# A change to a kernel

A Trainium2 kernel in raw Bass. Each change is traced through the code before it is run; then its result is given, and at the end why.

## The inputs

From the reference program:

~~~python
D_MODEL = 1024
BATCH = 1
SEQ = 256
DEPTH = 1
HEAD_DIM = 64
N_Q_HEADS = 8
N_KV_HEADS = 2
Q_PER_KV = N_Q_HEADS // N_KV_HEADS
ATTN_WIDTH = N_Q_HEADS * HEAD_DIM
KV_WIDTH = N_KV_HEADS * HEAD_DIM
WINDOW = 128
ATTN_BLOCK = WINDOW
ROPE_THETA = 10000.0
CONV_WIDTH = D_MODEL - ATTN_WIDTH
CONV_K = 3
IN_PROJ_WIDTH = ATTN_WIDTH + 2 * KV_WIDTH + 3 * CONV_WIDTH
SPLITS = (ATTN_WIDTH, ATTN_WIDTH + KV_WIDTH, ATTN_WIDTH + 2 * KV_WIDTH,
          ATTN_WIDTH + 2 * KV_WIDTH + CONV_WIDTH, ATTN_WIDTH + 2 * KV_WIDTH + 2 * CONV_WIDTH)
PEER_HEADS = 8
PEER_KEYS = 128
PEER_EXPERTS = PEER_KEYS * PEER_KEYS
PEER_TOPK = 16
PEER_QDIM = 256
PEER_HALF = PEER_QDIM // 2
PEER_CHUNK = 128
N_MOD = 6
EPS = 1e-6
NEG = -1e30
N_META = 16
S5_WIDTH = D_MODEL // 2
S5_GROUP = 16
S5_GROUPS = S5_WIDTH // S5_GROUP
S5_STATE = 64
DT_MIN = 1e-3
DT_MAX = 1e-1
M_HEADS = 4
M_DK = D_MODEL // 8
M_DV = D_MODEL // 4
M_QK_WIDTH = M_HEADS * M_DK
M_V_WIDTH = M_HEADS * M_DV
M_CHUNK = 64
def setup_inputs(seed=0):
    out = dict(first_inputs(seed))
    for name, value in second_inputs(seed + 1).items():
        if name != "x":
            out[name + "_2"] = value
    return out
def setup_inputs(seed=0):
    import zlib
    import numpy as np
    out = dict(_drawn_inputs(seed))
    spreads = {}
    factors = {'norm1_g': 6.857,
     'q_norm_g': 8.0,
     'k_norm_g': 8.0,
     'sinks': 64.0,
     'attn_out_g': 8.0,
     'conv_out_g': 8.0,
     'norm2_g': 8.0,
     'peer_wq': 3.906,
     'peer_subkeys': 3.933,
     'peer_u': 4.337,
     'peer_v': 3.873,
     'qk_conv_b_2': 8.0,
     's5_lambda_re_2': 64.0,
     's5_lambda_im_2': 58.248,
     's5_log_dt_2': 60.952,
     's5_b_re_2': 64.0,
     's5_b_im_2': 64.0,
     's5_c_re_2': 64.0,
     's5_c_im_2': 64.0,
     'm_norm_g_2': 7.803,
     'ln1_b_2': 2.681,
     'b_up_2': 4.607,
     'ln2_b_2': 2.759}
    for name, (base, spread) in spreads.items():
        noise = np.random.default_rng([zlib.crc32(name.encode()), seed]).standard_normal(out[name].shape)
        drawn = base * np.exp(spread * noise) if base else spread * noise
        out[name] = __import__('jax').numpy.asarray(drawn.astype(out[name].dtype))
    for name, factor in factors.items():
        out[name] = (out[name] * factor).astype(out[name].dtype)
    return out
~~~

## The kernel

This version passes the check below. Parts that the changes do not touch are left out, as marked.

~~~python
from contextlib import ExitStack
import math
import numpy as np
import concourse.bass as bass
from concourse import mybir
ALU = mybir.AluOpType
ACT = mybir.ActivationFunctionType
F32 = mybir.dt.float32
U32 = mybir.dt.uint32
I32 = mybir.dt.int32
X = mybir.AxisListType.X
P = 128
D = 1024
KD = D // P
SEQ = 256
TT = SEQ // P
META = 16
LEN = META + SEQ
HD = 64
NQ, NKV = 8, 2
QPK = NQ // NKV
AW = NQ * HD
QKW = (NQ + NKV) * HD
CW = D - AW
CT = CW // P
# ... lines 26 to 29 left out
HEADS, KEYS, TOPK = 8, 128, 16
# ... lines 31 to 33 left out
MH, DK, DV = 4, 128, 256
# ... lines 35 to 37 left out
TWO_PI = 2.0 * math.pi
C1 = 6.28125
# ... lines 40 to 46 stand in the diff
NU = 5
NV = 7
ACC = 4
ROUTE = 2 * TOPK
EXPERTS = HEADS * TOPK
H2_BANK = (6, 0)
SUM_BANK = 2
WQB_AT = {2 * _i: _i for _i in range(8)}
WQ_AT = {17: 8, 20: 9, 23: 10, 26: 11, 36: 12, 39: 13, 42: 14, 45: 15}
SCORE_AT = {15: [(0, 1), (1, 1)], 28: [(2, 0), (2, 1)], 47: [(3, 0), (3, 1)]}
ADA_AT = {52: 10, 56: 11}
PACK = [("c", KD), ("conv_w", 3 * CT), ("conv_g", CT), ("b_uqk", 12), ("qk_w", 32), ("qk_b", 8),
        ("lam_re", SI), ("lam_im", SI), ("s5_d", 4), ("b_up", FF // P)]
PACK_AT, PACK_W = {}, 0
for _name, _w in PACK:
    PACK_AT[_name] = (PACK_W, PACK_W + _w)
# ... lines 63 to 84 stand in the diff
    ada(10, 12)
    by_tile = [(nm + str(t), m) for t in range(TT) for nm in ("u", "q2", "k2") for m in range(4)]
    for nm, c in (("u", U0), ("q2", Q0), ("k2", K0)):
# ... lines 88 to 90 left out
    for nm, c in (("o2", O0), ("gs", GS0), ("gm", GM0)):
# ... lines 92 to 97 left out
    for n in range(2):
        add("wo", "w_o_2", 512 * n, 512, gs=[("wo", TT * n + t) for t in range(TT)])
    for n in range(8):
# ... lines 101 to 109 stand in the diff
NARROW = {("wq", _i): (0, 1) for _i in range(8, HP)}
NARROW.update({("wqb", _i): (0, 1) for _i in range(8)})
# ... lines 112 to 114 left out
GROUP_BANK, GROUP_USE = {}, {}
# ... lines 116 to 125 left out
def build(nc, T, out):
    with ExitStack() as ctx:
        def sb(name, shape, dt=F32):
            return ctx.enter_context(nc.sbuf_tensor(name, shape, dt))
        def sem(name):
            return ctx.enter_context(nc.semaphore(name))
# ... lines 132 to 136 left out
        ring = sb("weight_ring", [P, RING, CHUNK])
        xres = sb("xres", [P, TT, D])
        featT = sb("featT", [P, KD, LEN])
        hbuf = sb("hbuf", [P, TT, D])
        modr = sb("modr", [P, 6 * D])
        wk = sb("work", [P, 8704])
        G = sb("gathered", [P, GW * D])
        vec = sb("vectors", [P, 4 * D])
        pack = sb("pack", [P, PACK_W])
        ident = sb("ident", [P, P])
# ... lines 147 to 155 left out
        uT = sb("uT", [P, 4, LEN])
# ... lines 157 to 170 left out
        col2 = sb("mlstm_cols", [P, 52])
        psum = ctx.enter_context(nc.psum_tensor("psum", [P, 8, 512], F32))
        def pk(name):
            a, b = PACK_AT[name]
            return pack[:, a:b]
        qkv = G[:, 1024:2560].rearrange("p (t n) -> p t n", t=TT)
        qkr = G[:, 2560:3840].rearrange("p (t n) -> p t n", t=TT)
        S = G[:, 3840:4864].rearrange("p (j k) -> p j k", j=QPK)
        pT = G[:, 4864:5888].rearrange("p (b j q) -> p b j q", b=2, j=QPK)
# ... lines 180 to 186 stand in the diff
        junk_a = wk[:, 1280:2304]
        junk_x = wk[:, 2048:3072].rearrange("p (s n) -> p s n", s=2)
        junk_n2 = wk[:, 3072:4096]
        ada_part = vec[:, 2816:3840].rearrange("p (s n) -> p s n", s=2)
        rp = wk[:, 2304:3584].rearrange("p (n a b) -> p n a b", n=2, b=HD // 2)
        A1, A2, attn_g = vec[:, 0:D], vec[:, D:2 * D], vec[:, 2 * D:2 * D + AW]
        qg, kg = vec[:, 2560:2624], vec[:, 2624:2688]
        sinks = vec[:, 2688:2696]
        shift1, scale1, gate1, shift2, scale2, gate2 = (modr[:, D * i:D * (i + 1)] for i in range(6))
# ... lines 196 to 203 left out
        top = rt[:, 1728:1760].rearrange("p (h k) -> p h k", h=2)
# ... lines 205 to 209 left out
        sc = wk[:, 0:4096].rearrange("p (t b a k) -> p t b a k", t=TT, b=4, a=4)
# ... lines 211 to 239 left out
        gs = G[:, 5132:7180].rearrange("p (t n) -> p t n", t=TT)
# ... lines 241 to 246 left out
        PT = wk[:, 0:3072].rearrange("p (b h n) -> p b h n", b=3, h=MH)
        hm = wk[:, 3072:5120].rearrange("p (t n) -> p t n", t=TT)
        tmp2 = wk[:, 5120:7168].rearrange("p (t n) -> p t n", t=TT)
        ffT = wk[:, 0:8192].rearrange("p (k n) -> p k n", k=FF // P)
        m_norm, ln1_g, ln1_b = vec[:, 0:D], vec[:, D:2 * D], vec[:, 2 * D:3 * D]
        ln2_g, ln2_b = modr[:, 0:D], modr[:, D:2 * D]
        fin = G[:, 0:2048].rearrange("p (t n) -> p t n", t=TT)
        ring_full = [sem(f"ring_full{i}") for i in range(RING)]
        bank_full = [sem(f"bank_full{i}") for i in range(8)]
        bank_free = [sem(f"bank_free{i}") for i in range(8)]
        turned = sem("turned")
        turn_read = sem("turn_read")
        u_full = [sem(f"u_full{i}") for i in range(NU)]
        v_full = [sem(f"v_full{i}") for i in range(NV)]
        S_ = {}
        def flag(name):
            if name not in S_:
                S_[name] = sem(name)
            return S_[name]
        def group_wait(eng, name, i):
            g = (name, i)
            eng.wait_ge(bank_full[GROUP_BANK[g]], GROUP_USE[g] + 1)
        def bank_of(name, i):
            return psum[:, GROUP_BANK[(name, i)], :]
        def read_out(ins, name, i):
            ins.then_inc(bank_free[GROUP_BANK[(name, i)]], 1)
        block = ctx.enter_context(nc.Block())
        ss, sd, rs = (st[:, 2 * i:2 * i + 2] for i in range(3))
        qss, qrs = st[:, 12:32], st[:, 32:52]
        rmax, esink, den4 = st[:, 52:56], st[:, 56:60], st[:, 60:64]
        c_act = st[:, 64:72]
        eps_c, ln_eps_c = st[:, 72:73], st[:, 73:74]
# ... lines 279 to 283 left out
        css = wk[:, 3584:3840]
        lr, th, thk, thc, mag, cosv, sinv, lbr, lbi, fr, fi, n2, ta, tb, ts_ = (
# ... lines 286 to 297 stand in the diff
        turns += [("ada", i, 0) for i in (10, 11)]
        turns += [("meta", 0, q) for q in range(2)]
# ... lines 300 to 303 left out
        for nm in ("hm", "mix", "hb"):
            turns += [(nm, t, q) for t in range(TT) for q in range(2)]
        turn_no = {u: n for n, u in enumerate(turns)}
        def turn_bank(*u):
            return psum[:, 4 + turn_no[u] % 2, :]
        def turn_wait(eng, *u):
            eng.wait_ge(turned, turn_no[u] + 1)
        def turn_read_wait(eng, *u):
            eng.wait_ge(turn_read, turn_no[u] + 1)
        def read_wait(eng, name, i):
            g = (name, i)
            eng.wait_ge(bank_free[GROUP_BANK[g]], GROUP_USE[g] + 1)
        def summed_wait(eng, t):
            eng.wait_ge(flag("expert_summed"), EXPERTS * (t + 1))
# ... lines 318 to 321 left out
        def rowvec(name, lo, hi):
            return T[name][lo:hi].partition_broadcast(P)
        @block.sync
        def _(sp):
            for c, (_, w, k0, kt, col, n) in enumerate(CHUNKS):
                if c >= RING:
                    name, i = LAST_USE.get(c - RING, ("down", 0))
                    if name == "ada":
                        turn_wait(sp, "ada", i, 0)
                    elif c - RING in LAST_USE:
# ... lines 332 to 341 stand in the diff
                        sp.dma_start(dst, rowvec(name, 0, D)).then_inc(flag("in_ln0"), 16)
                    sp.dma_start(xmeta, T["meta_tokens_2"]).then_inc(flag("in_ln0"), 16)
                    sp.dma_start(bc_raw, T["s5_bc"]).then_inc(flag("in_bc"), 16)
# ... lines 345 to 351 stand in the diff
                            flag("in_bias2"), 16)
            for t in range(TT):
                sp.wait_ge(flag("fin_ready"), t + 1)
                sp.dma_start(out[t * P:(t + 1) * P, :], fin[:, t, :]).then_inc(flag("stored"), 16)
            sp.wait_ge(flag("stored"), 16 * TT)
        @block.gpsimd
        def _(pool):
# ... lines 359 to 401 left out
            def gather_v(e):
                r, k, slot = e // ROUTE, e % ROUTE, e % NV
                if e >= NV:
                    pool.wait_ge(flag("expert_summed"), e - NV + 1)
                pool.indirect_dma_start(
                    v_rows[:, slot, :], None, T["peer_v"],
                    bass.IndirectOffsetOnAxis(ap=expert_idx[:, r % 2, k:k + 1], axis=0),
                ).then_inc(v_full[slot], 16)
# ... lines 410 to 414 left out
            for t in range(3):
                for n in range(2):
                    read_wait(pool, "v2", 3 * n + t)
# ... lines 418 to 422 left out
            for i, (nm, dst) in enumerate((("o2", otok), ("gs", gs), ("gm", gm))):
                for j in range(2 * TT):
                    read_wait(pool, nm, j)
# ... lines 426 to 435 left out
        def _(pe):
            used = [0]
            def begin_turn(*u):
                if turn_no[u] >= 2:
                    pe.wait_ge(turn_read, turn_no[u] - 1)
                return turn_bank(*u)
            def transpose_tile(name, t, src, rows_=P, ready=None):
                for q in range(2):
                    bank = begin_turn(name, t, q)
                    if ready and q == 0:
                        pe.wait_ge(*ready)
                    for j in range(4):
                        k = 4 * q + j
                        last = pe.transpose(bank[:, j * rows_:(j + 1) * rows_],
                                            src[:, k * P:(k + 1) * P], ident[0:rows_, 0:rows_])
                    last.then_inc(turned, 1)
            def next_chunk():
                c = used[0]
                used[0] += 1
                pe.wait_ge(ring_full[c % RING], 16 * (c // RING + 1))
                kt, n = CHUNKS[c][3], CHUNKS[c][5]
                return ring[:, c % RING, 0:kt * n].rearrange("p (k n) -> p k n", k=kt)
            def group(name, i, lhs, rhs, kt, m, n, mid=None):
                bank, use = GROUP_BANK[(name, i)], GROUP_USE[(name, i)]
                if use:
                    pe.wait_ge(bank_free[bank], use)
                for k in range(kt):
# ... lines 463 to 466 left out
                last.then_inc(bank_full[bank], 1)
            def by_token(name, i, t, w, src, n=512, col=0, kt=KD, base=0, m=P, mid=None):
                group(name, i, lambda k: src[:, k, base + t * P:base + t * P + m],
                      lambda k: w[:, k, col:col + n], kt, m, n, mid)
# ... lines 471 to 478 stand in the diff
                        k = 2 * j + c
                        last = pe.matmul(bank[32 * j:32 * j + 32, :],
                                         c_act[:, k:k + 1].broadcast_to([P, 32]),
                                         w[:, k, :], start=(c == 0), stop=(c == 1))
                last.then_inc(turned, 1)
            def ada_sum(i):
                turn_read_wait(pe, "ada", i, 0)
                group("ada", i, lambda k: quarter_rows[:, :], lambda k: ada_part[:, i % 2, :], 1, P, 512)
# ... lines 487 to 515 left out
            def first_chunk(name, ready, nm):
                w = next_chunk()
                transpose_tile(name, 0, hbuf[:, 0, :], ready=(flag(ready), 1))
                turn_read_wait(pe, name, 0, 1)
                for t in range(TT):
                    lo, hi = t * P, (t + 1) * P
                    for m in range(4):
                        bank, use = GROUP_BANK[(nm, m)], GROUP_USE[(nm, m)]
                        if t == 0:
                            pe.wait_ge(bank_free[bank], use)
# ... lines 526 to 530 left out
                        if t:
                            last.then_inc(bank_full[bank], 1)
# ... lines 533 to 564 stand in the diff
                    bank = begin_turn("P", t, 2 * s + b)
                    for j in range(QPK):
# ... lines 567 to 572 stand in the diff
                        last = pe.matmul(psum[:, 6, j * HD:(j + 1) * HD], pT[:, b, j, :],
# ... lines 574 to 611 stand in the diff
                for j in range(4):
                    last = pe.transpose(bank[:, j * P:(j + 1) * P], attn[:, t, j * P:(j + 1) * P],
                                        ident[:, :])
                last.then_inc(turned, 1)
            def score_step(b, t):
                bank = begin_turn("sc", t, b)
                for j in range(4):
                    last = pe.matmul(bank[:, j * KEYS:(j + 1) * KEYS],
                                     qpT[:, t, 4 * b + j, :], skT[:, 4 * b + j, :],
# ... lines 621 to 635 stand in the diff
            for a in range(4):
                by_feature("wqa", a, wq_w[0], a, 0, P)
            pe.wait_ge(flag("in_sk"), 16)
# ... lines 639 to 644 stand in the diff
                by_feature("wqa", a, wq_w[1], a % 4, 0, P)
            for a in range(4, 8):
                read_wait(pe, "wqa", a)
            score_step(1, 0)
            transpose_tile("h2", 1, hbuf[:, 1, :], ready=(flag("h2_ready"), 2))
            turn_read_wait(pe, "h2", 1, 1)
            def sum_expert(e):
# ... lines 652 to 658 left out
                mm.then_inc(flag("expert_summed"), 1)
            in2_chunks = {}
            def tile_columns(nm, t):
                if t == 0:
                    in2_chunks[nm] = next_chunk()
# ... lines 664 to 670 stand in the diff
                    a = WQB_AT[e]
# ... lines 672 to 677 left out
                for b, t in SCORE_AT.get(e, ()):
                    for a in range(4 * b, 4 * b + 4):
                        read_wait(pe, "wqb" if b < 2 else "wq", a)
# ... lines 681 to 686 left out
            for e in range(EXPERTS):
                sum_expert(EXPERTS + e)
                if e == 40:
                    transpose_tile("meta", 0, xmeta, rows_=META, ready=(flag("meta_ready"), 1))
                    transpose_tile("h0", 0, hbuf[:, 0, :], ready=(flag("h0_ready"), 1))
                    turn_read_wait(pe, "h0", 0, 1)
# ... lines 693 to 884 left out
        def _(act):
            def load(dst, src, name):
                act.dma_start(dst, src).then_inc(flag(name), 16)
# ... lines 888 to 896 left out
            act.activation(c_act, pk("c"), ACT.Silu).then_inc(flag("c_act"), 1)
            def root(dst, src, n, eps, name):
                act.activation(dst, src, ACT.Sqrt, scale=1.0 / n, bias=eps).then_inc(flag(name), 1)
            def row_root(src, t, scratch, n, name):
                act.activation(scratch, src, ACT.Square, accum_out=ss[:, t:t + 1])
                act.drain()
                root(sd[:, t:t + 1], ss[:, t:t + 1], n, eps_c, name)
                act.drain()
            def read_turn(dst, src, *u, func=None, **kw):
                turn_wait(act, *u)
                ins = act.activation(dst, src, func, **kw) if func else act.copy(dst, src)
                ins.then_inc(turn_read, 1)
            def read_ada(i):
                if i >= 2:
                    group_wait(act, "ada", i - 2)
                read_turn(ada_part[:, i % 2, :], turn_bank("ada", i, 0), "ada", i, 0)
            act.wait_ge(flag("in_x"), 16)
            act.wait_ge(flag("consts"), 1)
            for t in range(TT):
# ... lines 916 to 925 left out
            def read_group(dst, name, i, n=512, m=P, func=None, **kw):
                group_wait(act, name, i)
                src = bank_of(name, i)[0:m, 0:n]
                ins = act.activation(dst, src, func, **kw) if func else act.copy(dst, src)
# ... lines 930 to 935 stand in the diff
            load(skT, T["subkeys"], "in_sk")
# ... lines 937 to 957 stand in the diff
            def unit_exp(unit):
                nk = P * (unit // NKV + 1)
                act.wait_ge(flag("S_shifted"), unit + 1)
                act.activation(S[:, :, 0:nk], S[:, :, 0:nk], ACT.Exp)
                act.activation(esink, esink, ACT.Exp).then_inc(flag("exp_done"), 1)
            def read_unit(unit):
                t, s = unit // NKV, unit % NKV
                for b in range(t + 1):
# ... lines 966 to 992 stand in the diff
            def read_scores(b, t):
# ... lines 994 to 999 left out
            def read_queries(name, a, t):
# ... lines 1001 to 1010 stand in the diff
                read_queries("wqa", a, 0)
# ... lines 1012 to 1020 left out
            def weigh_expert(e):
# ... lines 1022 to 1027 left out
                act.activation(wgt[:, col:col + 1], gel[:, col:col + 1], ACT.Copy,
                               scale=expert_gate[:, r % 2, k:k + 1])
# ... lines 1030 to 1032 left out
                act.activation(diag[:, e % 8, :], ident[:, :], ACT.Copy,
                               scale=wgt[:, col:col + 1]).then_inc(flag("diag_full"), 1)
# ... lines 1035 to 1219 left out
        def _(dve):
            def tt(o, a, b, op):
                return dve.tensor_tensor(o, a, b, op)
# ... lines 1223 to 1226 left out
            def stt(o, a, s, b, op0=ALU.mult, op1=ALU.add):
                return dve.scalar_tensor_tensor(out=o, in0=a, scalar=s, in1=b, op0=op0, op1=op1)
# ... lines 1229 to 1261 left out
            def add_mod(i):
                group_wait(dve, "ada", i)
                if i == 0:
                    dve.wait_ge(flag("in_mod"), 16)
                if i == 4:
                    dve.wait_ge(flag("in_mod2"), 16)
                sl = modr[:, 512 * i:512 * (i + 1)]
                read_out(tt(sl, sl, bank_of("ada", i), ALU.add), "ada", i)
# ... lines 1270 to 1279 left out
            def modulated(t, gain, shift, name):
                stt(hbuf[:, t, :], xres[:, t, :], rs[:, t:t + 1], gain, ALU.mult, ALU.mult)
                dve.drain()
                tt(hbuf[:, t, :], hbuf[:, t, :], shift, ALU.add).then_inc(flag(name), 1)
# ... lines 1284 to 1305 stand in the diff
                dve.drain()
                tt(v[:, 0:NQ, :], v[:, 0:NQ, :], over(qg, 1, NQ), ALU.mult)
# ... lines 1308 to 1317 left out
                for lo, at, op in ((0, 0, ALU.subtract), (32, 10, ALU.add)):
                    a, b = (rp[:, i, at:at + NQ, :].rearrange("p (s j) d -> p s j d", s=NKV)
                            for i in range(2))
# ... lines 1321 to 1332 stand in the diff
            def convolve():
                w = pk("conv_w").rearrange("p (k m) -> p k m", k=3)
                for m in range(CT):
                    ts(cy[:, m, :], hp[:, m, 0:SEQ], w[:, 0, m:m + 1])
                for k in (1, 2):
# ... lines 1338 to 1354 stand in the diff
                if t == 0:
                    dve.wait_ge(flag("in_vec2"), 32)
                stt(attn[:, t, :], attn[:, t, :], rs[:, t:t + 1], attn_g, ALU.mult,
                    ALU.mult).then_inc(flag("attn_normed"), 1)
            def unit_softmax(unit):
# ... lines 1360 to 1362 left out
                dve.wait_ge(flag("S_full"), unit + 1)
# ... lines 1364 to 1373 left out
            def unit_divide(unit):
                t, s = unit // NKV, unit % NKV
                dve.wait_ge(flag("exp_done"), unit + 1)
                dve.tensor_reduce(den4, S[:, :, 0:P * (t + 1)], X, ALU.add)
                dve.drain()
# ... lines 1379 to 1416 stand in the diff
                part = junk_x[:, n, :]
                read_out(tt(part, bank_of("out1", i), gate1[:, 512 * n:512 * (n + 1)], ALU.mult),
                         "out1", i)
                dve.drain()
# ... lines 1421 to 1431 stand in the diff
                t, b = r // 4, r % 4
                heads, halves = range(h0, h1), range(2 * h0, 2 * h1)
                hs, cols = slice(h0, h1), slice(TOPK * h0, TOPK * h1)
                if i == 0:
                    turn_read_wait(dve, "sc", t, b)
# ... lines 1437 to 1518 left out
                    route_piece(r + 2, k)
# ... lines 1520 to 1525 stand in the diff
            def variance(src, t, name, rows_=P, at=None):
                at = t if at is None else at
# ... lines 1528 to 1531 left out
                dve.bn_aggr(mv[0:rows_, at, :], bn[0:rows_, t, :, :]).then_inc(flag(name + "_var"), 1)
            def normalise(dst, src, t, g, b, name, ready=None, rows_=P, at=None):
                at = t if at is None else at
# ... lines 1535 to 1892 left out
            def residual(src, t, half):
                sl = slice(512 * half, 512 * (half + 1))
                last = stt(xres[:, t, sl], hbuf[:, t, sl], ALPHA, src)
                dve.drain()
                dve.bn_stats(bn[:, t, half, :], xres[:, t, sl])
                return last
# ... lines 1899 to 1969 left out
~~~

## The check

Each version is built for the chip and then run in the instruction-level simulator with its race detector on. The run must end, and the outputs must be finite and agree with the reference within bounds. A version can fail by a data race, a semaphore race, a deadlock, NaN or inf, wrong values, a read of memory that it has not written, or a refusal by the build. The simulator fills memory that was never written with NaN and refuses most reads of bytes that still belong to an earlier tile. The race detector takes semaphore waits and drains, with what follows from them, as order. Queue order serves between TensorE's matmuls and transposes, except in the row-tile case below; on another engine it does not order a compute instruction's write after an earlier compute instruction's read, whatever the distance. It also counts as data races, when nothing orders them, two engines on one PSUM bank and 32-partition quadrant, reads included; two matmuls from different row tiles of one tiling mode into one bank and quadrant; and two Pool instructions in which different Q7 cores both read or both write the same 16 partitions, the cores being counted from each operand's start partition. A wait on an engine's compute instruction covers its earlier compute instructions. Most reads of SBUF or PSUM bytes last written under another tensor's name are refused, padding included.

## Change 1, to the kernel above

~~~diff
--- before.py
+++ after.py
@@ -40,7 +40,7 @@
 C2 = float(np.float32(np.round((TWO_PI - C1) * 2.0 ** 22) / 2.0 ** 22))
 C3 = TWO_PI - C1 - C2
 PI_IN = 3.1415925
-RING = 3
+RING = 4
 CHUNK = 4096
 GW = 12
 STEPS = 8
@@ -63,22 +63,32 @@
     PACK_W += _w
 U0, Q0, K0, V0, O0, IF0, GS0, GM0 = 0, 512, 1024, 1536, 2560, 3584, 3592, 4616
 def plan():
-    chunks, groups = [], []
-    def add(name, w, c, n, k0=0, kt=KD, gs=()):
+    chunks, groups, lasts = [], [], []
+    def add(name, w, c, n, k0=0, kt=KD, gs=(), last=None):
         chunks.append((name, w, k0, kt, c, n))
         groups.append(list(gs))
-    def ada(lo, hi):
+        lasts.append(last or (gs[-1] if gs else None))
+    def ada(lo, hi, summed=True):
         for i in range(lo, hi):
-            add("ada", "ada_w", 512 * i, 512, gs=[("ada", i)])
+            add("ada", "ada_w", 512 * i, 512, gs=[("ada", i)] if summed else [], last=("ada", i))
+    def conv(j, nm):
+        add("in1", "w_in", 768 + 512 * j, 512, gs=[(nm, m) for m in range(4)])
     ada(0, 4)
     add("in1", "w_in", 0, 512, gs=[("q1", t) for t in range(TT)])
     add("in1", "w_in", 512, 256, gs=[("kv1", t) for t in range(TT)])
-    for j, nm in enumerate(("cb", "cc", "cu")):
-        add("in1", "w_in", 768 + 512 * j, 512, gs=[(nm, m) for m in range(4)])
-    ada(4, 10)
-    add("out1", "w_out", 0, 512, gs=[("out1", 0), ("out1", 2), ("out1", 1)])
-    add("out1", "w_out", 512, 512, gs=[("wqa", m) for m in range(4)] + [("out1", 3)])
-    add("wq", "peer_wq", 0, 512, gs=[("wqa", 4 + m) for m in range(4)] + [("wqb", m) for m in range(4)])
+    ada(4, 5)
+    conv(1, "cc")
+    ada(5, 6)
+    conv(2, "cu")
+    ada(8, 9)
+    conv(0, "cb")
+    ada(9, 10)
+    ada(6, 8, summed=False)
+    add("out1", "w_out", 0, 512, gs=[("out1", 0)], last=("out1", 1))
+    add("out1", "w_out", 512, 512, gs=[("out1", 2), ("ada", 6), ("ada", 7)], last=("out1", 3))
+    add("wq", "peer_wq", 0, 512, last=("wqb", 3),
+        gs=[("wqa", m) for m in range(4)] + [("out1", 1), ("out1", 3)]
+        + [("wqa", 4 + m) for m in range(4)] + [("wqb", m) for m in range(4)])
     add("wq", "peer_wq", 512, 512, gs=[("wqb", 4 + m) for m in range(4)])
     for n in (2, 3):
         add("wq", "peer_wq", 512 * n, 512, gs=[("wq", 4 * n + m) for m in range(4)])
@@ -101,9 +111,9 @@
         add("up", "w_up_2", 512 * n, 512, gs=[("up", 4 * n + m) for m in range(4)])
     for n in range(8):
         add("down", "w_down_2", 0, D, k0=4 * n, kt=4, gs=[])
-    return chunks, groups
-CHUNKS, GROUPS = plan()
-LAST_USE = {i: gs[-1] for i, gs in enumerate(GROUPS) if gs}
+    return chunks, groups, lasts
+CHUNKS, GROUPS, LASTS = plan()
+LAST_USE = {i: last for i, last in enumerate(LASTS) if last}
 LAST_ADA = max(i for i, c in enumerate(CHUNKS) if c[0] == "ada")
 for _i, _nm in enumerate(("u1", "q21", "k21")):
     LAST_USE[LAST_ADA + 1 + _i] = (_nm, 3)
@@ -180,7 +190,6 @@
         qT = G[:, 5888:6912].rearrange("p (t j q) -> p t j q", t=TT, j=QPK)
         kT = G[:, 6912:7168]
         attn = G[:, 7168:8192].rearrange("p (t n) -> p t n", t=TT)
-        cbT = G[:, 8192:9216].rearrange("p (m n) -> p m n", m=CT)
         hp = G[:, 9216:10248].rearrange("p (m n) -> p m n", m=CT)
         cy = G[:, 10248:11272].rearrange("p (m n) -> p m n", m=CT)
         junk = wk[:, 0:1280]
@@ -286,12 +295,11 @@
             s5c[:, i, :] for i in range(15))
         turns = [("ada", i, 0) for i in range(4)]
         turns += [("h1", t, q) for t in range(TT) for q in range(2)]
-        turns += [("qT", t, 0) for t in range(TT)] + [("kT", 0, 0)]
-        turns += [("P", 0, 0), ("P", 0, 2)]
-        turns += [("ada", i, 0) for i in (4, 5, 6)] + [("P", 1, 0), ("P", 1, 1), ("ada", 7, 0)]
-        turns += [("ada", i, 0) for i in (8, 9)] + [("css", 0, 0), ("P", 1, 2), ("P", 1, 3)]
-        turns += [("m", t, 0) for t in range(TT)]
-        turns += [("h2", 0, q) for q in range(2)] + [("sc", 0, 0), ("sc", 0, 1)]
+        turns += [("ada", 4, 0), ("qT", 0, 0), ("kT", 0, 0), ("ada", 5, 0), ("P", 0, 0)]
+        turns += [("qT", 1, 0), ("kT", 1, 0), ("P", 0, 2), ("ada", 8, 0), ("P", 1, 0), ("P", 1, 1)]
+        turns += [("css", 0, 0), ("ada", 9, 0), ("m", 0, 0), ("P", 1, 2), ("P", 1, 3)]
+        turns += [("ada", 6, 0), ("ada", 7, 0)] + [("h2", 0, q) for q in range(2)]
+        turns += [("sc", 0, 0), ("m", 1, 0), ("sc", 0, 1)]
         turns += [("h2", 1, q) for q in range(2)]
         for e in sorted(SCORE_AT):
             turns += [("sc", t, b) for b, t in SCORE_AT[e]]
@@ -332,10 +340,12 @@
                         group_wait(sp, *LAST_USE[c - RING])
                     else:
                         sp.wait_ge(flag("down_used"), c - RING - (len(CHUNKS) - 8) + 1)
+                if c == LAST_ADA + 4:
+                    sp.wait_ge(flag("expert_summed"), TT * EXPERTS - 6)
                 dst = ring[:, c % RING, 0:kt * n].rearrange("p (k n) -> p k n", k=kt)
                 src = T[w].rearrange("(k p) n -> p k n", p=P)[:, k0:k0 + kt, col:col + n]
                 sp.dma_start(dst, src).then_inc(ring_full[c % RING], 16)
-                if c == LAST_ADA + RING:
+                if c == LAST_ADA + 3:
                     turn_read_wait(sp, "sc", TT - 1, 3)
                     group_wait(sp, "ada", 11)
                     for dst, name in ((ln0_g, "ln0_g_2"), (ln0_b, "ln0_b_2")):
@@ -345,7 +355,7 @@
                     for i, lo in ((2, GS0), (3, GM0)):
                         sp.dma_start(vec[:, D * i:D * (i + 1)], rowvec("b_in_2", lo, lo + D)).then_inc(
                             flag("in_bias2"), 16)
-                if c == LAST_ADA + RING + 1:
+                if c == LAST_ADA + 4:
                     sp.wait_ge(flag("h0_ready"), TT)
                     for i, lo in ((0, V0), (1, O0)):
                         sp.dma_start(vec[:, D * i:D * (i + 1)], rowvec("b_in_2", lo, lo + D)).then_inc(
@@ -471,8 +481,8 @@
             def by_feature(name, i, w, m, lo, hi):
                 group(name, i, lambda k: w[:, k, m * P:(m + 1) * P], lambda k: featT[:, k, lo:hi],
                       KD, P, hi - lo)
-            def ada(i):
-                w = next_chunk()
+            def ada(i, w=None):
+                w = next_chunk() if w is None else w
                 bank = begin_turn("ada", i, 0)
                 for j in range(4):
                     for c in range(2):
@@ -533,32 +543,27 @@
                     if t == 0:
                         turn_read_wait(pe, name, 1, 1)
             tile_by_tile("h1", hbuf, "h1_ready", [("q1", lambda t: t, 512), ("kv1", lambda t: t, 256)])
-            for nm in ("cb", "cc"):
-                w = next_chunk()
-                for m in range(4):
-                    by_feature(nm, m, w, m, 0, SEQ)
-            pe.wait_ge(flag("rope_done"), 1)
-            for t in range(TT):
+            def turn_rotated(t):
+                pe.wait_ge(flag("rope_done"), t + 1)
                 bank = begin_turn("qT", t, 0)
                 for j in range(QPK):
                     last = pe.transpose(bank[:, j * P:(j + 1) * P],
                                         qkr[:, t, j * P:(j + 1) * P], ident[:, :])
                 last.then_inc(turned, 1)
-            bank = begin_turn("kT", 0, 0)
-            for t in range(TT):
-                last = pe.transpose(bank[:, t * P:(t + 1) * P], qkr[:, t, AW:QKW], ident[:, :])
-            last.then_inc(turned, 1)
+                bank = begin_turn("kT", t, 0)
+                pe.transpose(bank[:, 0:P], qkr[:, t, AW:QKW], ident[:, :]).then_inc(turned, 1)
             def unit_scores(unit):
                 t, s = unit // NKV, unit % NKV
                 nk = P * (t + 1)
                 if unit:
                     pe.wait_ge(flag("O_read"), unit)
+                turn_read_wait(pe, "kT", t, 0)
                 for j in range(QPK):
                     last = pe.matmul(psum[:, 6 + j // 2, (j % 2) * 256:(j % 2) * 256 + nk],
                                      qT[64 * s:64 * s + 64, t, j, :], kT[64 * s:64 * s + 64, 0:nk],
                                      start=True, stop=True)
                 last.then_inc(flag("S_full"), 1)
-            def unit_values(unit):
+            def unit_turn(unit):
                 t, s = unit // NKV, unit % NKV
                 pe.wait_ge(flag("exp_done"), unit + 1)
                 for b in range(t + 1):
@@ -567,6 +572,8 @@
                         last = pe.transpose(bank[:, j * P:(j + 1) * P],
                                             S[:, j, b * P:(b + 1) * P], ident[:, :])
                     last.then_inc(turned, 1)
+            def unit_values(unit):
+                t, s = unit // NKV, unit % NKV
                 turn_read_wait(pe, "P", t, 2 * s + t)
                 for j in range(QPK):
                     for b in range(t + 1):
@@ -574,38 +581,49 @@
                                          qkv[:, b, QKW + s * HD:QKW + (s + 1) * HD],
                                          start=(b == 0), stop=(b == t))
                 last.then_inc(flag("O_full"), 1)
+            def conv_in(nm, m, w):
+                by_feature(nm, m, w, m, 0, SEQ)
+            ada(4)
             w = next_chunk()
-            turn_read_wait(pe, "kT", 0, 0)
+            conv_in("cc", 0, w)
+            conv_in("cc", 1, w)
+            turn_rotated(0)
+            ada_sum(4)
+            conv_in("cc", 2, w)
             unit_scores(0)
-            by_feature("cu", 0, w, 0, 0, SEQ)
-            by_feature("cu", 1, w, 1, 0, SEQ)
+            conv_in("cc", 3, w)
+            ada(5)
+            unit_turn(0)
+            w = next_chunk()
+            conv_in("cu", 0, w)
+            ada_sum(5)
             unit_values(0)
+            conv_in("cu", 1, w)
+            turn_rotated(1)
             unit_scores(1)
-            by_feature("cu", 2, w, 2, 0, SEQ)
-            by_feature("cu", 3, w, 3, 0, SEQ)
+            conv_in("cu", 2, w)
+            unit_turn(1)
+            conv_in("cu", 3, w)
             unit_values(1)
+            ada(8)
+            w = next_chunk()
+            conv_in("cb", 0, w)
+            ada_sum(8)
             unit_scores(2)
-            ada(4)
-            ada(5)
-            ada_sum(4)
-            ada(6)
-            ada_sum(5)
+            conv_in("cb", 1, w)
+            conv_in("cb", 2, w)
+            unit_turn(2)
+            conv_in("cb", 3, w)
             unit_values(2)
-            ada(7)
-            ada_sum(6)
-            unit_scores(3)
-            ada(8)
-            ada_sum(7)
-            ada(9)
-            ada_sum(8)
             bank = begin_turn("css", 0, 0)
             pe.wait_ge(flag("conv_sq"), 1)
             for m in range(CT):
                 last = pe.matmul(bank[:, 0:SEQ], ones[:, :], hp[:, m, 0:SEQ],
                                  start=(m == 0), stop=(m == CT - 1))
             last.then_inc(turned, 1)
+            unit_scores(3)
+            ada(9)
             ada_sum(9)
-            unit_values(3)
             def turn_attention(t):
                 bank = begin_turn("m", t, 0)
                 pe.wait_ge(flag("attn_normed"), t + 1)
@@ -621,15 +639,18 @@
                                      start=True, stop=True)
                 last.then_inc(turned, 1)
             turn_attention(0)
+            ada_w = {i: next_chunk() for i in (6, 7)}
+            w_out = [next_chunk()]
             pe.wait_ge(flag("conv_merged"), 1)
             turn_read_wait(pe, "m", 0, 0)
-            w_out = [next_chunk()]
             by_token("out1", 0, 0, w_out[0], featT)
+            unit_turn(3)
             w_out.append(next_chunk())
-            by_token("out1", 2, 0, w_out[1], featT)
-            turn_attention(1)
-            turn_read_wait(pe, "m", 1, 0)
-            by_token("out1", 1, 1, w_out[0], featT)
+            by_token("out1", 2, 0, w_out[1], featT, mid=lambda: unit_values(3))
+            ada(6, ada_w[6])
+            ada(7, ada_w[7])
+            ada_sum(6)
+            ada_sum(7)
             transpose_tile("h2", 0, hbuf[:, 0, :], ready=(flag("h2_ready"), 1))
             turn_read_wait(pe, "h2", 0, 1)
             wq_w = {0: next_chunk()}
@@ -639,6 +660,10 @@
             for a in range(4):
                 read_wait(pe, "wqa", a)
             score_step(0, 0)
+            turn_attention(1)
+            pe.wait_ge(flag("conv_merged"), 2)
+            turn_read_wait(pe, "m", 1, 0)
+            by_token("out1", 1, 1, w_out[0], featT)
             by_token("out1", 3, 1, w_out[1], featT)
             wq_w[1] = next_chunk()
             for a in range(4, 8):
@@ -664,7 +689,9 @@
                 lo, hi = tile_range(t)
                 for m in range(4):
                     by_feature(nm + str(t), m, in2_chunks[nm], m, lo, hi)
-            read_wait(pe, "out1", 3)
+            for t in range(TT):
+                read_wait(pe, "out1", TT * 1 + t)
+            read_wait(pe, "out1", 1)
             for e in range(EXPERTS):
                 sum_expert(e)
                 if e in WQB_AT:
@@ -930,6 +957,21 @@
                 read_out(ins, name, i)
             for t in range(TT):
                 to_features("h1", t, t * P)
+            def read_heads(t):
+                read_group(qkv[:, t, 0:AW], "q1", t)
+                read_group(qkv[:, t, AW:768], "kv1", t, n=256)
+            def head_roots(t):
+                act.wait_ge(flag("qk_ss"), t + 1)
+                at = slice(10 * t, 10 * t + 10)
+                root(qrs[:, at], qss[:, at], HD, eps_c, "qk_sd")
+            def read_rotated(t):
+                src = turn_bank("qT", t, 0).rearrange("p (j n) -> p j n", j=QPK)
+                read_turn(qT[:, t, :, :], src, "qT", t, 0)
+                read_turn(kT[:, t * P:(t + 1) * P], turn_bank("kT", t, 0)[:, 0:P], "kT", t, 0)
+            def read_gate(m):
+                read_group(hp[:, m, 2:2 + SEQ], "cc", m, n=SEQ)
+            read_heads(0)
+            head_roots(0)
             load(modr[:, 2 * D:], rowvec("ada_b", 2 * D, 6 * D), "in_mod2")
             load(A2, rowvec("norm2_g", 0, D), "in_vec2")
             load(attn_g, rowvec("attn_out_g", 0, AW), "in_vec2")
@@ -937,21 +979,13 @@
             load(w_if[:, :, :], T["w_if"], "in_if")
             load(b_if[:, :], T["b_if"], "in_if")
             load(s5_dt[:, :], T["log_dt"], "in_dt")
-            for t in range(TT):
-                read_group(qkv[:, t, 0:AW], "q1", t)
-            for t in range(TT):
-                read_group(qkv[:, t, AW:768], "kv1", t, n=256)
-            for m in range(CT):
-                read_group(cbT[:, m, :], "cb", m, n=SEQ)
-                if m == 1:
-                    act.wait_ge(flag("qk_ss"), 1)
-                    root(qrs, qss, HD, eps_c, "qk_sd")
-            for m in range(CT):
-                read_group(hp[:, m, 2:2 + SEQ], "cc", m, n=SEQ)
-            for t in range(TT):
-                src = turn_bank("qT", t, 0).rearrange("p (j n) -> p j n", j=QPK)
-                read_turn(qT[:, t, :, :], src, "qT", t, 0)
-            read_turn(kT, turn_bank("kT", 0, 0)[:, 0:SEQ], "kT", 0, 0)
+            read_heads(1)
+            read_ada(4)
+            head_roots(1)
+            read_gate(0)
+            read_gate(1)
+            read_rotated(0)
+            read_gate(2)
             def read_attention(t):
                 src = turn_bank("m", t, 0).rearrange("p (j n) -> p j n", j=4)
                 read_turn(featT[:, 0:4, t * P:(t + 1) * P], src, "m", t, 0)
@@ -966,27 +1000,23 @@
                     src = turn_bank("P", t, 2 * s + b).rearrange("p (j n) -> p j n", j=QPK)
                     read_turn(pT[:, b, :, :], src, "P", t, 2 * s + b)
             unit_exp(0)
+            read_gate(3)
+            read_ada(5)
             read_unit(0)
+            read_rotated(1)
             unit_exp(1)
             read_unit(1)
-            read_ada(4)
-            read_ada(5)
+            read_ada(8)
             unit_exp(2)
-            read_ada(6)
             read_unit(2)
+            read_turn(css, turn_bank("css", 0, 0)[:, 0:SEQ], "css", 0, 0, func=ACT.Sqrt,
+                      scale=1.0 / CW, bias=eps_c)
             act.wait_ge(flag("attn_done"), 1)
             row_root(attn[:, 0, :], 0, junk_a[:, 0:AW], AW, "at_sd")
-            read_ada(7)
-            read_ada(8)
+            read_ada(9)
+            read_attention(0)
             unit_exp(3)
-            read_ada(9)
-            read_turn(css, turn_bank("css", 0, 0)[:, 0:SEQ], "css", 0, 0, func=ACT.Sqrt,
-                      scale=1.0 / CW, bias=eps_c)
             read_unit(3)
-            read_attention(0)
-            act.wait_ge(flag("attn_done"), 2)
-            row_root(attn[:, 1, :], 1, junk_a[:, 0:AW], AW, "at_sd")
-            read_attention(1)
             def keep_rows(t):
                 act.wait_ge(flag("h2_ready"), t + 1)
                 act.copy(h2_rows[t], hbuf[:, t, :]).then_inc(flag("h2_kept"), 1)
@@ -1001,10 +1031,15 @@
                 read_group(qpT[:, t, a, :], name, a, n=P)
             act.wait_ge(flag("x1_ready"), 1)
             row_root(xres[:, 0, :], 0, junk_n2, D, "n2_sd")
+            read_ada(6)
+            read_ada(7)
+            act.wait_ge(flag("attn_done"), 2)
+            row_root(attn[:, 1, :], 1, junk_a[:, 0:AW], AW, "at_sd")
             to_features("h2", 0, 0)
             for a in range(4):
                 read_queries("wqa", a, 0)
             read_scores(0, 0)
+            read_attention(1)
             keep_rows(0)
             softmax_exp(0)
             for a in range(4, 8):
@@ -1284,22 +1319,19 @@
             for t in range(TT):
                 modulated(t, A1, shift1, "h1_ready")
             dve.wait_ge(flag("in_vec"), 16 * 3)
+            dve.wait_ge(flag("rope_tab"), 1)
             for t in range(TT):
                 read_wait(dve, "q1", t)
                 read_wait(dve, "kv1", t)
-            for t in range(TT):
-                sq = junk[:, 0:QKW]
+                at = slice(10 * t, 10 * t + 10)
+                sq = junk[:, QKW * t:QKW * (t + 1)]
                 tt(sq, qkv[:, t, 0:QKW], qkv[:, t, 0:QKW], ALU.mult)
                 dve.drain()
-                dve.tensor_reduce(qss[:, 10 * t:10 * t + 10],
-                                  sq.rearrange("p (h d) -> p h d", d=HD), X, ALU.add)
-                dve.drain()
-            dve.engine_nop().then_inc(flag("qk_ss"), 1)
-            dve.wait_ge(flag("qk_sd"), 1)
-            dve.reciprocal(qrs, qrs)
-            dve.wait_ge(flag("rope_tab"), 1)
-            dve.drain()
-            for t in range(TT):
+                dve.tensor_reduce(qss[:, at], sq.rearrange("p (h d) -> p h d", d=HD), X, ALU.add)
+                dve.drain().then_inc(flag("qk_ss"), 1)
+                dve.wait_ge(flag("qk_sd"), t + 1)
+                dve.reciprocal(qrs[:, at], qrs[:, at])
+                dve.drain()
                 v = qkv[:, t, 0:QKW].rearrange("p (h d) -> p h d", d=HD)
                 o = qkr[:, t, :].rearrange("p (h d) -> p h d", d=HD)
                 tt(v, v, over(qrs[:, 10 * t:10 * t + 10], 2, HD), ALU.mult)
@@ -1321,12 +1353,9 @@
                     tt(oq[:, :, :, lo:lo + 32], a, b, op)
                     tt(o[:, NQ:10, lo:lo + 32], rp[:, 0, at + NQ:at + 10, :],
                        rp[:, 1, at + NQ:at + 10, :], op)
-                dve.drain()
-            dve.engine_nop().then_inc(flag("rope_done"), 1)
-            for m in range(CT):
+                dve.drain().then_inc(flag("rope_done"), 1)
+            def gate_convolution(m):
                 read_wait(dve, "cc", m)
-                read_wait(dve, "cb", m)
-            def gate_convolution(m):
                 group_wait(dve, "cu", m)
                 sl = hp[:, m, 2:2 + SEQ]
                 read_out(tt(sl, sl, bank_of("cu", m)[:, 0:SEQ], ALU.mult), "cu", m)
@@ -1338,17 +1367,23 @@
                     dve.drain()
                     for m in range(CT):
                         stt(cy[:, m, :], hp[:, m, k:k + SEQ], w[:, k, m:m + 1], cy[:, m, :])
-                dve.drain()
-                tt(cy, cy, cbT, ALU.mult)
-                dve.drain()
-                tt(hp[:, :, 0:SEQ], cy, cy, ALU.mult).then_inc(flag("conv_sq"), 1)
-            def merge_convolution():
-                turn_read_wait(dve, "css", 0, 0)
-                dve.reciprocal(css, css)
+            def finish_convolution():
                 dve.drain()
                 for m in range(CT):
-                    last = stt(featT[:, CT + m, 0:SEQ], cy[:, m, :], pk("conv_g")[:, m:m + 1], css,
-                               ALU.mult, ALU.mult)
+                    group_wait(dve, "cb", m)
+                    read_out(tt(cy[:, m, :], cy[:, m, :], bank_of("cb", m)[:, 0:SEQ], ALU.mult), "cb", m)
+                    dve.drain()
+                    last = tt(hp[:, m, 0:SEQ], cy[:, m, :], cy[:, m, :], ALU.mult)
+                last.then_inc(flag("conv_sq"), 1)
+            def merge_convolution(t):
+                if t == 0:
+                    turn_read_wait(dve, "css", 0, 0)
+                cols = slice(t * P, (t + 1) * P)
+                dve.reciprocal(css[:, cols], css[:, cols])
+                dve.drain()
+                for m in range(CT):
+                    last = stt(featT[:, CT + m, cols], cy[:, m, cols], pk("conv_g")[:, m:m + 1],
+                               css[:, cols], ALU.mult, ALU.mult)
                 last.then_inc(flag("conv_merged"), 1)
             def attention_norm(t):
                 inverse_root("at", t)
@@ -1379,38 +1414,41 @@
                 tt(den4, den4, esink, ALU.add)
                 dve.drain()
                 dve.reciprocal(den4, den4)
+            def unit_out(unit):
+                t, s = unit // NKV, unit % NKV
                 dve.drain()
                 dve.wait_ge(flag("O_full"), unit + 1)
                 tt(attn[:, t, 256 * s:256 * s + 256].rearrange("p (j d) -> p j d", j=QPK),
                    psum[:, 6, 0:256].rearrange("p (j d) -> p j d", j=QPK),
                    over(den4, 2, HD), ALU.mult).then_inc(flag("O_read"), 1)
                 turn_read_wait(dve, "P", t, 2 * s + t)
+            add_mod(4)
             unit_softmax(0)
             unit_divide(0)
             gate_convolution(0)
+            add_mod(5)
+            unit_out(0)
             gate_convolution(1)
             unit_softmax(1)
             unit_divide(1)
-            dve.drain().then_inc(flag("attn_done"), 1)
             gate_convolution(2)
             gate_convolution(3)
+            unit_out(1)
+            dve.drain().then_inc(flag("attn_done"), 1)
+            convolve()
+            add_mod(8)
             unit_softmax(2)
-            convolve()
-            add_mod(4)
-            add_mod(5)
             unit_divide(2)
+            finish_convolution()
+            unit_out(2)
+            merge_convolution(0)
             attention_norm(0)
-            add_mod(6)
+            merge_convolution(1)
             unit_softmax(3)
-            add_mod(7)
-            add_mod(8)
-            merge_convolution()
             add_mod(9)
             dve.drain()
             stt(A2, scale2, 1.0, A2, ALU.add, ALU.mult)
             unit_divide(3)
-            dve.drain().then_inc(flag("attn_done"), 1)
-            attention_norm(1)
             def residual(t, n):
                 i = TT * n + t
                 group_wait(dve, "out1", i)
@@ -1421,11 +1459,16 @@
                 sl = xres[:, t, 512 * n:512 * (n + 1)]
                 return tt(sl, sl, part, ALU.add)
             residual(0, 0)
+            unit_out(3)
+            dve.drain().then_inc(flag("attn_done"), 1)
             residual(0, 1).then_inc(flag("x1_ready"), 1)
             inverse_root("n2", 0)
-            modulated(0, A2, shift2, "h2_ready")
-            residual(1, 0)
+            stt(hbuf[:, 0, :], xres[:, 0, :], rs[:, 0:1], A2, ALU.mult, ALU.mult)
+            add_mod(6)
+            add_mod(7)
             dve.drain()
+            tt(hbuf[:, 0, :], hbuf[:, 0, :], shift2, ALU.add).then_inc(flag("h2_ready"), 1)
+            attention_norm(1)
             def route_piece(n, i):
                 r = 0 if n < 2 else n - 1
                 h0, h1 = (n, n + 1) if n < 2 else (0, 2)
@@ -1520,6 +1563,7 @@
             for i in range(ROUTE_PIECES):
                 route_piece(0, i)
                 dve.drain()
+            residual(1, 0)
             residual(1, 1).then_inc(flag("x1_ready"), 1)
             inverse_root("n2", 1)
             modulated(1, A2, shift2, "h2_ready")
~~~

### Trace

1. The hunks in order.
 - `RING = 4`: `weight_ring` and the `ring_full` semaphores.
 - `plan()`: chunk and group order, `lasts`; ada chunks now run 0-3, 4, 5, 8, 9, 6, 7.
 - `LAST_USE` is built from `LASTS`.
 - `cbT` in `G` is removed.
 - `turns`: new order for banks 4 and 5.
 - SP: one new `expert_summed` wait, and `LAST_ADA + 3` and `+ 4` as constants.
 - PE: `ada(i, w)`, `turn_rotated(t)`, `unit_turn` split from `unit_values`, a new interleave, `out1` groups 1 and 3 later, two `read_wait`s before the experts.
 - ScalarE: `read_heads`, `head_roots`, `read_rotated`, `read_gate`, with a new order of `read_ada`.
 - VectorE: per-tile rope, `finish_convolution` from PSUM, `merge_convolution(t)`, `unit_out`, `add_mod` and `residual` moved.

2. Space. The ring grows by 4096 × 4 = 16384 bytes per partition. The printed large tensors are ring 65536, xres 8192, featT 8704, hbuf 8192, modr 24576, work 34816, gathered 49152 and vectors 16384, together 215552. With ident 512 and uT 4352 this is 220416. The active size is 229376. The Trainium skill's SBUF page gives about 208 KiB (212992) once a 16 KiB descriptor scratch is reserved, which would refuse the build. `nc` is passed in, its reservation is not printed, and about 23 allocation lines are left out. This stays an open risk of refusal rather than a finding.

3. Ring order. From 0 the chunks are ada0-3, q1 (4), kv1 (5), ada4 (6), cc (7), ada5 (8), cu (9), ada8 (10), cb (11), ada9 (12), ada6 (13), ada7 (14), out1 (15, 16), wq (17, 18). PE calls `next_chunk` as ada(4), cc, ada(5), cu, ada(8), cb, ada(9), then `{i: next_chunk() for i in (6, 7)}`, then `w_out`. The order matches. Could holding 13, 14 and 15 starve chunk 16? Slot 0 was chunk 12's, released by `turn_wait(sp, "ada", 9, 0)`, which `ada(9)` has signalled. Chunk 17 needs only ada 6's turn, and `ada(6, ada_w[6])` precedes `wq_w = {0: next_chunk()}`. This closes.

4. Turn order. PE makes ada4, qT0, kT0, ada5, P(0,0), qT1, kT1, P(0,2), ada8, P(1,0), P(1,1), css, ada9, m0, P(1,2), P(1,3), ada6, ada7, h2, sc(0,0), m1, sc(0,1). The list agrees. ScalarE reads `read_ada(4)`, `read_rotated(0)`, `read_ada(5)`, unit 0, `read_rotated(1)`, unit 1, `read_ada(8)`, unit 2, css, `read_ada(9)`, `read_attention(0)`, unit 3, `read_ada(6)`, `read_ada(7)`, h2, scores, `read_attention(1)`: the same order. Turn numbers alone cause no stall.

5. `read_ada` itself is not in the diff:
`if i >= 2: group_wait(act, "ada", i - 2)`
followed by `read_turn(ada_part[:, i % 2, :], ...)`. The wait protects a slot of `ada_part` until the sum two indices earlier has read it. Under the old order 4, 5, 6, 7, 8, 9 the index i - 2 was always an earlier sum. Does it still hold?
 - i = 4: waits on group ada 2, summed in the opening phase. Closes.
 - i = 5: waits on ada 3. Closes.
 - i = 8: waits on ada 6. This is the first new case.

6. Where ada 6 is summed. PE runs `ada(8)`, `next_chunk()`, `conv_in("cb", 0, w)`, `ada_sum(8)`, `unit_scores(2)`, ..., `ada_sum(9)`, `turn_attention(0)`, `out1` 0 and 2, `ada(6, ada_w[6])`, `ada(7, ada_w[7])`, `ada_sum(6)`. So `ada_sum(6)` follows `ada_sum(8)` in PE's program.
 `ada_sum(8)` begins with `turn_read_wait(pe, "ada", 8, 0)`. That count is incremented only by ScalarE's `read_turn` inside `read_ada(8)`, and ScalarE is held before it by `group_wait(act, "ada", 6)`. ScalarE waits for PE's ada 6 sum; PE waits for ScalarE's ada 8 read.

7. Could another group satisfy that wait? `group_wait` asks `bank_full[GROUP_BANK[g]]` to reach `GROUP_USE[g] + 1`. The bank-assignment lines 116 to 125 are left out. PE's own `group` uses `GROUP_USE` as the number of earlier groups on a bank, in `pe.wait_ge(bank_free[bank], use)`. The plan places `("ada", 6)` after `("out1", 2)` and hence after ada 8 and ada 9. The value `use + 1` is then reached only by ada 6's own `last.then_inc(bank_full[bank], 1)`. The groups PE finishes before `ada_sum(8)` are all earlier in the plan, at most `use` of them on that bank. The wait stays unmet on whichever bank ada 6 has.

8. Can either engine step past? The queues follow program order. On PE a later wait is not reached until `turn_read_wait` passes. On ScalarE `read_ada(8)` stands between `read_unit(1)` and `unit_exp(2)`. `turn_read` counts turns in order, so no later read by ScalarE can supply it. VectorE then stops at `add_mod(8)`, and SP stops once the ring fills. The cycle is closed on every schedule, provided the run gets as far as `read_ada(8)`.

9. Does the run get that far? PE's first trips need `rope_done` 1. VectorE waits `read_wait` q1 0 and kv1 0, then `qk_sd` 1. ScalarE's `read_heads(0)` and `head_roots(0)` supply these. `read_heads(1)` needs only PE's earlier groups, and `read_ada(4)` needs `ada(4)`, which PE issues first. `head_roots(1)` needs `qk_ss` 2, which VectorE raises after tile 0's rope without needing PE.
 `ada_sum(4)` needs `read_ada(4)`. `unit_scores(0)` needs kT 0. The exp, P(0,0) and `unit_values(0)` follow. `add_mod(5)` precedes `unit_out(0)`, and `ada_sum(5)` precedes `unit_values(0)`, so the order fits. `unit_scores(1)` waits `O_read` 1, which `unit_out(0)` gives. Unit 1 is alike. The stall at ada 8 is reached.

10. Remaining places, briefly. `finish_convolution` multiplies `cy` in SBUF by one PSUM bank, so it has one PSUM input and is legal on VectorE. `merge_convolution(1)` needs no new css wait, since tile 0's wait covers the whole css read. `read_wait(pe, "out1", 1)` is implied by the loop over 2 and 3 or is merely extra. `unit_turn(3)` before `unit_values(3)` keeps the P reads ahead of `turn_read_wait(pe, "P", 1, 3)`. The SP wait for 250 `expert_summed` is reachable: chunk `LAST_ADA + 4` is an input-projection chunk, and the second sum loop, `sum_expert(EXPERTS + e)`, takes no chunk in its printed lines; the rest is left out.

11. Weighing. The stale index in `read_ada` is certain on every schedule: ScalarE at `group_wait(act, "ada", 6)` and PE at `turn_read_wait(pe, "ada", 8, 0)` wait on each other for ever. Ahead of it in time stands only the possible refusal over SBUF space, which depends on the unprinted reservation. The forecast is a deadlock in the attention phase.

Verdict before the run: it deadlocks (chance of passing: 3 in 100).

### Result

The version was refused by the build.

~~~text
AssertionError: ran out of SBUF while allocating tensor vectors (dt.float32[128, 4096]); need 16384B, have 13664B (base=215680, top=229344)
  line 2011, in kernel: build(nc, T, out)
  line 154, in build: vec = sb("vectors", [P, 4 * D])
  line 139, in sb: return ctx.enter_context(nc.sbuf_tensor(name, shape, dt))
~~~

## Trying a fix

Step 2 left this open. The message says `vectors` needs 16384 bytes per partition but finds 13664, which is 229344 - 215680. `RING = 4` adds one slot of `CHUNK` floats, exactly 16384 bytes; without it the base is 199296 and `vectors` fits. Removing `cbT` returns nothing, as it is a view of `gathered`. No printed tensor can give up a slot, so `RING` returns to 3. Chunk 16 then reuses chunk 13's slot, so `ada(6, ...)` must precede `w_out.append`. `read_ada` must wait for the slot's previous sum, curing steps 5 to 8. Since `m` 1 now follows the first scores, routing must also wait for it: `attn` lies in `gathered`, which expert rows likely overwrite.

~~~diff
--- before.py
+++ after.py
@@ -41,5 +41,5 @@
 C3 = TWO_PI - C1 - C2
 PI_IN = 3.1415925
-RING = 4
+RING = 3
 CHUNK = 4096
 GW = 12
@@ -646,8 +646,8 @@
             by_token("out1", 0, 0, w_out[0], featT)
             unit_turn(3)
+            ada(6, ada_w[6])
+            ada(7, ada_w[7])
             w_out.append(next_chunk())
             by_token("out1", 2, 0, w_out[1], featT, mid=lambda: unit_values(3))
-            ada(6, ada_w[6])
-            ada(7, ada_w[7])
             ada_sum(6)
             ada_sum(7)
@@ -936,5 +936,5 @@
             def read_ada(i):
                 if i >= 2:
-                    group_wait(act, "ada", i - 2)
+                    group_wait(act, "ada", {6: 8, 7: 9, 8: 4, 9: 5, 10: 6, 11: 7}.get(i, i - 2))
                 read_turn(ada_part[:, i % 2, :], turn_bank("ada", i, 0), "ada", i, 0)
             act.wait_ge(flag("in_x"), 16)
@@ -1561,4 +1561,5 @@
                 if r and r + 1 < STEPS and k < ROUTE_PIECES:
                     route_piece(r + 2, k)
+            turn_wait(dve, "m", 1, 0)
             for i in range(ROUTE_PIECES):
                 route_piece(0, i)
~~~

The allocation total returns to that of the passing kernel. Chunks 16 and 17 wait for ada turns 6 and 7, which PE now issues before asking for them; turn order is unchanged. Each `ada_part` slot waits for a sum already issued. The added VectorE wait needs only `attention_norm(1)`, which precedes it. The left-out bank assignment and aliases of `work` or `gathered` remain the main risks, so a pass is likelier than not. Chance of passing: 66 in 100.

The patched version passed the check.

The pass confirms the space cure; the other hunks were not tested alone, and the patched version was not run on a chip. The patch gives up the fourth slot. The VectorE wait for `m` 1 guesses at left-out lines. "No printed tensor can give up a slot" is not shown, since the left-out lines may use any part of the large tensors. "needs only `attention_norm(1)`" omits `score_step(0, 0)`, ahead of it on PE.

## Why change 1 failed

The rule is the allocator's space limit: the SBUF tensors held at one time must together fit in a partition beside what is reserved. It comes from the message, and the slot's size from the code. Before the change three slots left enough room for `vectors` and for everything allocated after it. The message's `top`, 229344, is an end address and not the room for tensors: `base` stands 16512 bytes above the 199168 of the printed tensors from `weight_ring` to `gathered`, which fits a 16 KiB reservation below them and 128 bytes more.

On a chip. The build refuses this version, so no program exists and nothing reaches a chip.

The trace in hindsight. Step 2 had the cause in hand and dropped it: "This stays an open risk of refusal rather than a finding." Its sums, 215552 and 220416, are right. The second exceeds the page's 212992 by 7424 before the remaining tensors are added, so the stated usable size already decided the case. It was assumed that a reservation had to appear in the kernel to count.

Step 11 repeated this with "depends on the unprinted reservation" and ranked a run-time stall above a refusal that comes before any run.

Steps 5 to 8 found a separate cycle. The printed code supports it, but no run showed it, since the build stopped first. The patched version does not have it: there ada 8 waits on ada 4, the earlier user of the same `ada_part` slot.

To carry over. When a change adds or enlarges an SBUF tensor, add the bytes per partition of all tensors held at one time and compare the sum with the usable size after the descriptor scratch, about 208 KiB per partition on trn2, not with the full 224 KiB. Where allocations are left out, a printed sum above the limit decides the case, and one below it does not. Dropping a view of another tensor frees no space.
